# Two-layer transformer trunk with three gated attention branches and an MLP

A Trainium2 kernel in Tile, and a series of changes to it. Each change is traced through the code, then its result is given.

The kernel runs two layers over 512 tokens. Each layer has a top-k masked attention A, a local and strided attention B and a windowed attention C with sinks, whose outputs are mixed under tanh gates, followed by a squared-ReLU MLP. Matmul operands are split into `hi` and `lo` parts by `nc.scalar` and `nc.vector`, multiplied on `nc.tensor` into eight PSUM banks (tags `g`, `l`, `t`, `o`) and evacuated to SBUF. The stages are Python generators whose yields mark points at which they can be interleaved. Working tiles come from tagged slots of pool `sb`, among them 17 arena slots of 4 KiB; constants lie in `cp`, and the residual passes between layers through DRAM tiles in `dr`. The framework derives all semaphores from tile accesses and frees a slot after the last access to its tile.

## The kernel

This version passes the check below.

~~~python
import math
from fractions import Fraction
from contextlib import ExitStack
import numpy as np
import concourse.bacc as _bacc
import concourse.bass as bass
import concourse.tile as tile
from concourse import mybir
from concourse._compat import with_exitstack
from concourse.bass_utils import run_bass_kernel_spmd
from concourse.masks import make_identity
F32 = mybir.dt.float32
F32R = mybir.dt.float32r
BF16 = mybir.dt.bfloat16
I32 = mybir.dt.int32
AF = mybir.ActivationFunctionType
ALU = mybir.AluOpType
P = 128
T = 512
NT = 4
D = 1024
NK = 8
HD = 64
DEPTH = 2
EPS = 1e-6
NEG = -1.0e30
TAKEN = -3.0e38
TOPK = 128
SC = 0.125
OFF_A, OFF_IQ, OFF_IK = 0, 512, 1024
OFF_BQ, OFF_BK, OFF_BV = 1096, 1864, 2632
OFF_CQ, OFF_CK = 3400, 3912
OFF_G = 4168
def f32(ap):
    return ap.bitcast(F32)
class Trunk:
    def __init__(self, ctx, tc, ins, out, dbg=None):
        self.tc, self.nc, self.ins, self.out = tc, tc.nc, ins, out
        self.dbg = dbg or {}
        pool = lambda n, **kw: ctx.enter_context(tc.tile_pool(name=n, **kw))
        self.cp = pool("cp", bufs=1)
        self.sb = pool("sb", bufs=2)
        self.ps = pool("ps", bufs=2, space=bass.MemoryType.PSUM)
        self.dr = pool("dr", bufs=1, space=bass.MemoryType.DRAM)
        self.n = 0
    def uid(self, s):
        self.n += 1
        return f"{s}_{self.n}"
    BUFS = dict(a=17, raw=2, hi=5, lo=5, t=6, sg=3, pt=3, lg=3, st=24, mb=3)
    def st(self, shape, tag, dt=F32, bufs=None):
        return self.sb.tile(shape, dt, tag=tag, name=self.uid(tag), bufs=bufs or self.BUFS[tag])
    def arena(self, shape, dt=F32R):
        return self.st(shape, "a", dt)
    def psum(self, shape, tag):
        return self.ps.tile(shape, F32, tag=tag, name=self.uid("ps" + tag),
                            bufs=dict(g=3, l=2, t=2, o=1)[tag])
    def dump(self, name, ap):
        if name in self.dbg:
            self.nc.sync.dma_start(self.dbg[name], ap)
    def consts(self):
        nc, cp = self.nc, self.cp
        self.ident = cp.tile([P, P], F32, name="ident")
        make_identity(nc, self.ident)
        w = self.st([P, 4, P], "t")
        nc.gpsimd.memset(w, 0.0)
        le, gt, ge, d16 = (w[:, i, :] for i in range(4))
        tri = lambda o, pat, cm, base: nc.gpsimd.affine_select(
            out=o, in_=o, pattern=[[pat, P]], compare_op=ALU.is_ge, fill=NEG,
            base=base, channel_multiplier=cm)
        tri(le, -1, 1, 0)
        tri(gt, 1, -1, -1)
        tri(ge, 1, -1, 0)
        it = self.st([P, P], "t", I32)
        nc.gpsimd.iota(it, pattern=[[-1, P]], base=P, channel_multiplier=1)
        nc.vector.tensor_scalar(it, it, 3, None, op0=ALU.bitwise_and)
        nc.vector.tensor_copy(d16, it)
        nc.vector.tensor_scalar(d16, d16, 0.5, NEG, op0=ALU.is_gt, op1=ALU.mult)
        tri(d16, -1, 1, 0)
        self.m_le = cp.tile([P, P], BF16, name="m_le")
        nc.vector.tensor_copy(self.m_le, le)
        self.m_c = cp.tile([P, 2, P], BF16, name="m_c")
        self.m_b0 = cp.tile([P, 2, P], BF16, name="m_b0")
        self.m_b1 = cp.tile([P, 2, P], BF16, name="m_b1")
        for m, x, y in ((self.m_c, gt, le), (self.m_b0, ge, le), (self.m_b1, le, d16)):
            nc.vector.tensor_copy(m[:, 0, :], x)
            nc.vector.tensor_copy(m[:, 1, :], y)
        self.mhalf = cp.tile([P, 1], F32, name="mhalf")
        nc.gpsimd.memset(self.mhalf, -0.5)
        sel = cp.tile([4, 2, P], F32, name="sel")
        nc.gpsimd.memset(sel, 1.0)
        for pr in range(2):
            s2 = sel[:, pr, :]
            nc.gpsimd.affine_select(out=s2, in_=s2, pattern=[[1, P]], compare_op=ALU.is_ge,
                                    fill=0.0, base=pr * P, channel_multiplier=-64)
            nc.gpsimd.affine_select(out=s2, in_=s2, pattern=[[-1, P]], compare_op=ALU.is_ge,
                                    fill=0.0, base=63 - pr * P, channel_multiplier=64)
        self.sel = cp.tile([4, 2, P], F32R, name="selr")
        nc.vector.tensor_copy(self.sel, sel)
    def rope_tables(self):
        nc, cp = self.nc, self.cp
        pos = cp.tile([P, NT], I32, name="pos")
        nc.sync.dma_start(pos, self.ins["positions"].rearrange("o (b p) -> p (o b)", p=P))
        posf = cp.tile([P, NT], F32, name="posf")
        nc.vector.tensor_copy(posf, pos)
        inv = cp.tile([P, 32], F32, name="inv")
        vals = (10000.0 ** (-np.arange(32) / 32)).astype(np.float32)
        for i in range(32):
            nc.gpsimd.memset(inv[:, i : i + 1], float(vals[i]))
        n = NT * 32
        ft = lambda: self.st([P, n], "t")
        v = nc.vector
        ang = cp.tile([P, n], F32, name="ang")
        for b in range(NT):
            v.tensor_scalar(ang[:, b * 32 : b * 32 + 32], inv, posf[:, b : b + 1], None, op0=ALU.mult)
        whole = cp.tile([P, n], I32, name="whole")
        v.tensor_copy(whole, ang)
        wf = cp.tile([P, n], F32, name="wf")
        v.tensor_copy(wf, whole)
        s3 = cp.tile([P, n], F32, name="s3")
        v.tensor_tensor(s3, ang, wf, op=ALU.subtract)
        v.tensor_scalar(s3, s3, float(np.float32(1 / (2 * math.pi))), None, op0=ALU.mult)
        s1 = cp.tile([P, n], F32, name="s1")
        s2 = cp.tile([P, n], F32, name="s2")
        inv2pi = Fraction(INV_2PI_NUM, 1 << 160)
        for j in range(4):
            c = (inv2pi * (1 << (8 * j))) % 1
            c1 = Fraction(int(c * (1 << 12)), 1 << 12)
            c2 = Fraction(int((c - c1) * (1 << 24)), 1 << 24)
            c3 = c - c1 - c2
            pi = self.st([P, n], "t", I32)
            if j == 0:
                v.tensor_scalar(pi, whole, 255, None, op0=ALU.bitwise_and)
            elif j < 3:
                v.tensor_scalar(pi, whole, 8 * j, 255, op0=ALU.arith_shift_right, op1=ALU.bitwise_and)
            else:
                v.tensor_scalar(pi, whole, 24, None, op0=ALU.arith_shift_right)
            pf = ft()
            v.tensor_copy(pf, pi)
            if j == 0:
                v.tensor_scalar(s1, pf, float(c1), None, op0=ALU.mult)
                v.tensor_scalar(s2, pf, float(c2), None, op0=ALU.mult)
            else:
                v.scalar_tensor_tensor(s1, pf, float(c1), s1, op0=ALU.mult, op1=ALU.add)
                v.scalar_tensor_tensor(s2, pf, float(c2), s2, op0=ALU.mult, op1=ALU.add)
            v.scalar_tensor_tensor(s3, pf, float(c3), s3, op0=ALU.mult, op1=ALU.add)
        def frac(x):
            xi = self.st([P, n], "t", I32)
            v.tensor_copy(xi, x)
            xf = ft()
            v.tensor_copy(xf, xi)
            v.tensor_tensor(x, x, xf, op=ALU.subtract)
        def wrap(x):
            g = ft()
            v.tensor_scalar(g, x, 0.5, None, op0=ALU.is_gt)
            v.tensor_tensor(x, x, g, op=ALU.subtract)
            g = ft()
            v.tensor_scalar(g, x, -0.5, None, op0=ALU.is_lt)
            v.tensor_tensor(x, x, g, op=ALU.add)
        frac(s1)
        wrap(s1)
        v.tensor_tensor(s2, s2, s3, op=ALU.add)
        v.tensor_tensor(s1, s1, s2, op=ALU.add)
        wrap(s1)
        self.cos = cp.tile([P, NT, 64], F32, name="cos")
        self.sin = cp.tile([P, NT, 64], F32, name="sin")
        two_pi = float(np.nextafter(np.float32(2 * math.pi), np.float32(0)))
        s1v = s1.rearrange("p (b d) -> p b d", d=32)
        nc.scalar.activation(self.sin[:, :, 32:64], s1v, AF.Sin, scale=two_pi)
        nc.vector.tensor_scalar(self.sin[:, :, 0:32], self.sin[:, :, 32:64], -1.0, None, op0=ALU.mult)
        v.tensor_scalar(s1, s1, 0.25, None, op0=ALU.add)
        wrap(s1)
        for h in range(2):
            nc.scalar.activation(self.cos[:, :, h * 32 : h * 32 + 32], s1v, AF.Sin, scale=two_pi)
    def norm(self, h, gb):
        nc = self.nc
        ss = self.st([P, 1], "st")
        junk = self.arena([P, D], F32)
        nc.scalar.activation(junk, h, AF.Square, accum_out=ss)
        ms = self.st([P, 1], "st")
        nc.vector.tensor_scalar(ms, ss, 1.0 / D, EPS, op0=ALU.mult, op1=ALU.add)
        rs = self.st([P, 1], "st")
        nc.gpsimd.tensor_tensor(rs, ms, self.mhalf, op=ALU.pow)
        u = junk
        nc.vector.scalar_tensor_tensor(u, h, rs, gb, op0=ALU.mult, op1=ALU.mult)
        return u
    def gain(self, ap):
        gb = self.arena([P, D], F32)
        self.nc.sync.dma_start(gb, ap.partition_broadcast(P))
        return gb
    def norm_T(self, h, gb, tb, uT):
        nc = self.nc
        u = self.norm(h, gb)
        for half in range(2):
            ps = self.psum([P, 4, P], "t")
            for i in range(4):
                k = half * 4 + i
                nc.tensor.transpose(ps[:, i, :], u[:, k * P : (k + 1) * P], self.ident)
            hi = uT["hi"][:, half * 4 : half * 4 + 4, tb * P : (tb + 1) * P]
            lo = uT["lo"][:, half * 4 : half * 4 + 4, tb * P : (tb + 1) * P]
            nc.scalar.copy(hi, ps)
            nc.vector.tensor_tensor(lo, ps, f32(hi), op=ALU.subtract)
    def load(self, parts, width):
        nc = self.nc
        raw = self.st([P, 1024], "raw")
        for dst, src in parts:
            nc.sync.dma_start(dst(raw), src)
        hi = self.st([P, 1024], "hi", F32R)
        lo = self.st([P, 1024], "lo", F32R)
        nc.scalar.copy(hi[:, :width], raw[:, :width])
        nc.vector.tensor_tensor(lo[:, :width], raw[:, :width], f32(hi[:, :width]), op=ALU.subtract)
        return hi, lo
    def load_chunk(self, w, k0, nk, cols):
        n = sum(c for _, c in cols)
        out = []
        for k in range(k0, k0 + nk, 2):
            parts = []
            off = 0
            for c0, c in cols:
                def dst(raw, off=off, c=c):
                    return raw[:, : 2 * n].rearrange("p (k n) -> p k n", k=2)[:, :, off : off + c]
                parts.append((dst, w[k * P : (k + 2) * P, c0 : c0 + c].rearrange("(k p) n -> p k n", p=P)))
                off += c
            hi, lo = self.load(parts, 2 * n)
            for i in range(2):
                out.append((hi[:, i * n : (i + 1) * n], lo[:, i * n : (i + 1) * n]))
        return out
    def mm3(self, out, lhs, rhs, start, stop):
        nc = self.nc
        (lh, ll), (rh, rl) = lhs, rhs
        nc.tensor.matmul(out, lh, rh, start=start, stop=False)
        nc.tensor.matmul(out, lh, rl, start=False, stop=False)
        nc.tensor.matmul(out, ll, rh, start=False, stop=stop)
    def gemm_tok(self, uT, w, cols, tbs, evac):
        n = sum(c for _, c in cols)
        wk = self.load_chunk(w, 0, NK, cols)
        for tb in tbs:
            ps = self.psum([P, T], "g")
            for k in range(NK):
                lhs = tuple(uT[x][:, k, tb * P : (tb + 1) * P] for x in ("hi", "lo"))
                self.mm3(ps[:, :n], lhs, wk[k], k == 0, k == NK - 1)
            evac(tb, ps)
            yield
    def rope(self, src, tb, nh, dup=1):
        nc = self.nc
        x = src.rearrange("p (h two d) -> p h two d", two=2, d=32)
        c = self.cos[:, tb : tb + 1, :].to_broadcast([P, nh, 64])
        s = self.sin[:, tb : tb + 1, :].rearrange("p o (two d) -> p o two d", two=2).to_broadcast([P, nh, 2, 32])
        t1 = self.st([P, T], "t")
        t2 = self.st([P, T], "t")
        v1 = t1[:, : nh * 64].rearrange("p (h d) -> p h d", d=64)
        v2 = t2[:, : nh * 64].rearrange("p (h two d) -> p h two d", two=2, d=32)
        nc.vector.tensor_tensor(v1, src.rearrange("p (h d) -> p h d", d=64), c, op=ALU.mult)
        nc.vector.tensor_tensor(v2, x[:, :, ::-1, :], s, op=ALU.mult)
        v2 = t2[:, : nh * 64].rearrange("p (h d) -> p h d", d=64)
        if dup == 1:
            nc.vector.tensor_tensor(v1, v1, v2, op=ALU.add)
            return t1
        o = self.st([P, T], "t")
        ov = o[:, : nh * dup * 64].rearrange("p (h e d) -> p h e d", e=dup, d=64)
        nc.vector.tensor_tensor(
            ov, v1.unsqueeze(2).to_broadcast([P, nh, dup, 64]),
            v2.unsqueeze(2).to_broadcast([P, nh, dup, 64]), op=ALU.add)
        return o
    def transposes(self, src, n):
        ps = self.psum([P, 4, P], "t")
        for i in range(n):
            self.nc.tensor.transpose(ps[:, i, :], src[:, i * P : (i + 1) * P], self.ident)
        return ps
    def stack_q(self, roped, nh):
        nc = self.nc
        q = self.arena([P, 8, P])[:, :nh, :]
        np_ = nh // 2
        ps = self.transposes(roped, np_)
        for e in range(2):
            src = ps[e * 64 : e * 64 + 64, :np_, :]
            hi = q[0:64, e::2, :]
            nc.scalar.copy(hi, src)
            nc.vector.tensor_tensor(q[64:128, e::2, :], src, f32(hi), op=ALU.subtract)
        return q
    def dup_k(self, roped, n, tb, dst):
        nc = self.nc
        ps = self.transposes(roped, n)
        for i in range(n):
            hi = dst[i][:, 0, tb * P : (tb + 1) * P]
            nc.scalar.copy(hi, ps[:, i, :])
            nc.vector.tensor_tensor(dst[i][:, 1, tb * P : (tb + 1) * P], ps[:, i, :], f32(hi), op=ALU.subtract)
    def stack_v(self, src, dst):
        nc = self.nc
        nc.scalar.copy(dst[:, 0:64], src)
        nc.vector.tensor_tensor(dst[:, 64:128], src, f32(dst[:, 0:64]), op=ALU.subtract)
    def qk(self, out, q, k, c0, n):
        nc = self.nc
        nc.tensor.matmul(out, q, k[:, 0, c0 : c0 + n], start=True, stop=False)
        nc.tensor.matmul(out, q, k[:, 1, c0 : c0 + n], start=False, stop=True)
    def softmax(self, ps_list, masks, n, init=None, sink=None, normalize=True):
        nc = self.nc
        nh = len(ps_list)
        lg = self.st([P, 1024], "lg")
        nm = self.st([P, 4], "st")
        den = self.st([P, 4], "st")
        for i, ps in enumerate(ps_list):
            li = lg[:, i * n : (i + 1) * n]
            nc.vector.tensor_tensor_reduce(
                out=li, in0=ps, in1=masks[i], scale=-SC, scalar=init[i] if init else 3.0e38,
                op0=ALU.add, op1=ALU.min, accum_out=nm[:, i : i + 1])
        for i in range(nh):
            li = lg[:, i * n : (i + 1) * n]
            nc.scalar.activation(li, li, AF.Exp, bias=nm[:, i : i + 1], scale=-1.0, accum_out=den[:, i : i + 1])
        if sink is not None:
            es = self.st([P, 4], "st")
            nc.vector.tensor_tensor(es[:, :nh], sink, nm[:, :nh], op=ALU.add)
            nc.scalar.activation(es[:, :nh], es[:, :nh], AF.Exp)
            nc.vector.tensor_tensor(den[:, :nh], den[:, :nh], es[:, :nh], op=ALU.add)
        if normalize:
            rd = self.st([P, 4], "st")
            nc.vector.reciprocal(rd[:, :nh], den[:, :nh])
            for i in range(nh):
                li = lg[:, i * n : (i + 1) * n]
                nc.vector.tensor_scalar(li, li, rd[:, i : i + 1], None, op0=ALU.mult)
        return lg, nm, den
    def split_pt(self, ps, n):
        nc = self.nc
        pt = self.st([P, 2, T], "pt", F32R)
        nc.scalar.copy(pt[:, 0, :n], ps)
        nc.vector.tensor_tensor(pt[:, 1, :n], ps, f32(pt[:, 0, :n]), op=ALU.subtract)
        return pt
    def av_shared(self, pts, vs, n):
        nc = self.nc
        ps = self.psum([P, T], "o")
        for i, (pt, v) in enumerate(zip(pts, vs)):
            nc.tensor.matmul(ps[:, :n], v, pt[:, 0, :n], start=i == 0, stop=False)
            nc.tensor.matmul(ps[:, :n], v, pt[:, 1, :n], start=False, stop=i == len(pts) - 1)
        return ps
    def put_o(self, ps, heads, qb, oT):
        nc = self.nc
        n = len(heads) * P
        t = self.st([P, T], "t")
        nc.scalar.copy(t[0:64, :n], ps[64:128, :n])
        for i, hd in enumerate(heads):
            o = oT(hd // 2)[(hd % 2) * 64 : (hd % 2) * 64 + 64, qb * P : (qb + 1) * P]
            nc.vector.tensor_tensor(o, ps[0:64, i * P : (i + 1) * P], t[0:64, i * P : (i + 1) * P], op=ALU.add)
    def idx_project(self, uT, w):
        self.iq = {}
        def ev(tb, ps):
            self.iq[tb] = self.stack_q(self.rope(ps, tb, 8), 8)
        yield from self.gemm_tok(uT, w, [(OFF_IQ, 512)], range(1, NT), ev)
    def small_project(self, uT, w, l):
        nc = self.nc
        self.ikd = self.arena([P, 2, T])
        self.ckd = [self.arena([P, 2, T]) for _ in range(2)]
        self.cv = self.arena([P, NT, 2, P])
        self.iw = {}
        def ev(tb, ps):
            sq = self.st([P, 64], "st64", bufs=4)
            ss = self.st([P, 1], "st")
            nc.scalar.activation(sq, ps[:, 0:64], AF.Square, accum_out=ss)
            ms = self.st([P, 1], "st")
            nc.vector.tensor_scalar(ms, ss, 1.0 / HD, EPS, op0=ALU.mult, op1=ALU.add)
            rs = self.st([P, 1], "st")
            nc.gpsimd.tensor_tensor(rs, ms, self.mhalf, op=ALU.pow)
            ikn = self.st([P, 64], "st64", bufs=4)
            nc.vector.scalar_tensor_tensor(ikn, ps[:, 0:64], rs, self.ikg[l], op0=ALU.mult, op1=ALU.mult)
            iw = self.st([P, 8], "iw", bufs=8)
            nc.vector.tensor_scalar(iw, ps[:, 64:72], float(np.float32(8 ** -0.5)), None, op0=ALU.mult)
            self.iw[tb] = iw
            self.dup_k(self.rope(ikn, tb, 1, dup=2), 1, tb, [self.ikd])
            self.dup_k(self.rope(ps[:, 72:200], tb, 2, dup=2), 2, tb, self.ckd)
            for g in range(2):
                self.stack_v(ps[:, 200 + 64 * g : 264 + 64 * g], self.cv[:, tb, g, :])
        yield from self.gemm_tok(uT, w, [(OFF_IK, 72), (OFF_CK, 256)], range(NT), ev)
    def idx_score(self):
        nc = self.nc
        self.score = {}
        a2, a1 = self.arena([P, D], F32), self.arena([P, D], F32)
        accs = {3: a2[:, 0:T], 2: a1[:, 0:T], 1: a2[:, T:D]}
        for qb in (3, 2, 1):
            n = (qb + 1) * P
            acc = accs[qb]
            for h in range(8):
                ps = self.psum([P, T], "l")
                self.qk(ps[:, :n], self.iq[qb][:, h, :], self.ikd, 0, n)
                rel = self.st([P, T], "t")
                nc.scalar.activation(rel[:, :n], ps[:, :n], AF.Relu, scale=SC)
                wcol = self.iw[qb][:, h : h + 1]
                if h == 0:
                    nc.vector.tensor_scalar(acc[:, :n], rel[:, :n], wcol, None, op0=ALU.mult)
                else:
                    nc.vector.scalar_tensor_tensor(acc[:, :n], rel[:, :n], wcol, acc[:, :n], op0=ALU.mult, op1=ALU.add)
                yield
            dg = acc[:, qb * P : n]
            nc.vector.tensor_tensor(dg, dg, self.m_le, op=ALU.add)
            self.score[qb] = acc
            self.dump(f"score{qb}", acc)
            yield
    def topk(self):
        nc = self.nc
        self.mask_a = {0: self.m_le}
        for qb in (1, 2, 3):
            n = (qb + 1) * P
            acc = self.score[qb]
            for r in range(TOPK // 8):
                m8 = self.st([P, 8], "m8", bufs=4)
                nc.vector.max(out=m8, in_=acc[:, :n])
                nc.vector.match_replace(out=acc[:, :n], in_to_replace=m8, in_values=acc[:, :n], imm_value=TAKEN)
                yield
            mb = self.st([P, T], "mb", BF16)
            nc.vector.tensor_scalar(mb[:, :n], acc[:, :n], -2.0e38, NEG, op0=ALU.is_gt, op1=ALU.mult)
            self.mask_a[qb] = mb
            yield
    def a_project(self, uT, w):
        self.aq = {}
        self.akd = self.arena([P, 2, T])
        self.av = self.arena([P, NT, P])
        def ev(tb, ps):
            self.stack_v(ps[:, 448:512], self.av[:, tb, :])
            r = self.rope(ps[:, :448], tb, 7)
            self.aq[tb] = self.stack_q(r, 6)
            k2 = self.st([P, T], "t")
            self.nc.vector.tensor_copy(
                k2[:, :P].rearrange("p (e d) -> p e d", e=2),
                r[:, 384:448].unsqueeze(1).to_broadcast([P, 2, 64]))
            self.dup_k(k2, 1, tb, [self.akd])
        yield from self.gemm_tok(uT, w, [(OFF_A, 512)], range(NT), ev)
    def a_attend(self):
        nc = self.nc
        self.oA = [self.arena([P, 2, T], F32), self.arena([P, 2, T], F32)]
        oT = lambda p: self.oA[p // 2][:, p % 2, :]
        for qb in range(NT):
            n = (qb + 1) * P
            for h0 in (0, 3):
                lgs = []
                for hs in ((h0, h0 + 1), (h0 + 2,)):
                    pss = []
                    for h in hs:
                        ps = self.psum([P, T], "l")
                        self.qk(ps[:, :n], self.aq[qb][:, h, :], self.akd, 0, n)
                        pss.append(ps[:, :n])
                    lg, _, _ = self.softmax(pss, [self.mask_a[qb][:, :n]] * len(hs), n)
                    lgs += [lg[:, i * n : (i + 1) * n] for i in range(len(hs))]
                    yield
                pts = []
                for sb in range(qb + 1):
                    ps = self.psum([P, 4, P], "t")
                    for i in range(3):
                        nc.tensor.transpose(ps[:, i, :], lgs[i][:, sb * P : (sb + 1) * P], self.ident)
                    pts.append(self.split_pt(ps.rearrange("p h q -> p (h q)")[:, : 3 * P], 3 * P))
                    yield
                ps = self.av_shared(pts, [self.av[:, sb, :] for sb in range(qb + 1)], 3 * P)
                self.put_o(ps, [h0, h0 + 1, h0 + 2], qb, oT)
                yield
    def c_project(self, uT, w):
        self.cq = {}
        def ev(tb, ps):
            self.cq[tb] = self.stack_q(self.rope(ps, tb, 8), 8)
        yield from self.gemm_tok(uT, w, [(OFF_CQ, 512)], range(NT), ev)
    def c_attend(self, l):
        nc = self.nc
        self.oC = [self.arena([P, 2, T], F32), self.arena([P, 2, T], F32)]
        oT = lambda p: self.oC[p // 2][:, p % 2, :]
        for qb in range(NT):
            b0 = max(qb - 1, 0)
            nb = qb - b0 + 1
            n = nb * P
            mask = self.m_c.rearrange("p b c -> p (b c)")[:, 2 * P - n :]
            for g in range(2):
                pss = []
                for i in range(4):
                    if i % 2 == 0:
                        ps = self.psum([P, T], "l")
                    o = ps[:, (i % 2) * 256 : (i % 2) * 256 + n]
                    self.qk(o, self.cq[qb][:, 4 * g + i, :], self.ckd[g], b0 * P, n)
                    pss.append(o)
                lg, _, _ = self.softmax(
                    pss, [mask] * 4, n,
                    init=[self.nsink[l][:, 4 * g + i : 4 * g + i + 1] for i in range(4)],
                    sink=self.sink[l][:, 4 * g : 4 * g + 4])
                yield
                pts = []
                for sb in range(nb):
                    ps = self.psum([P, 4, P], "t")
                    for i in range(4):
                        nc.tensor.transpose(ps[:, i, :], lg[:, i * n + sb * P : i * n + (sb + 1) * P], self.ident)
                    pts.append(self.split_pt(ps.rearrange("p h q -> p (h q)"), T))
                    yield
                ps = self.av_shared(pts, [self.cv[:, b0 + sb, g, :] for sb in range(nb)], T)
                self.put_o(ps, [4 * g + i for i in range(4)], qb, oT)
                yield
    def b_alloc(self):
        self.stat_n = self.st([P, 2, NT, 4], "bst", bufs=6)
        self.stat_c = self.st([P, 2, NT, 4], "bst", bufs=6)
    def b_project(self, uT, w, pr):
        nc = self.nc
        res = {}
        for which, off in (("q", OFF_BQ), ("k", OFF_BK), ("v", OFF_BV)):
            cols = [(off + g * 256 + pr * P, P) for g in range(3)]
            if which != "v":
                dst = [self.arena([P, 2, T]) for _ in range(3)]
                res[which] = dst
                def ev(tb, ps, dst=dst):
                    r = self.rope(ps[:, :384], tb, 6)
                    pt = self.transposes(r, 3)
                    s = slice(tb * P, (tb + 1) * P)
                    nc.scalar.copy(dst[0][:, 0, s], pt[:, 0, :])
                    nc.vector.tensor_tensor(dst[0][:, 1, s], pt[:, 0, :], f32(dst[0][:, 0, s]), op=ALU.subtract)
                    for g in (1, 2):
                        src = pt[:, g, :].rearrange("p (j r) -> p r j", r=4)
                        hi, lo = (dst[g][:, x, :].rearrange("p (r j) -> p r j", r=4)[:, :, tb * 32 : tb * 32 + 32]
                                  for x in (0, 1))
                        nc.scalar.copy(hi, src)
                        nc.vector.tensor_tensor(lo, src, f32(hi), op=ALU.subtract)
            else:
                v0 = self.arena([P, 2, NT, P])
                raw = self.arena([P, NT, 256], F32)
                res["v0"] = v0
                def ev(tb, ps, v0=v0, raw=raw):
                    nc.scalar.copy(v0[:, 0, tb, :], ps[:, 0:P])
                    nc.vector.tensor_tensor(v0[:, 1, tb, :], ps[:, 0:P], f32(v0[:, 0, tb, :]), op=ALU.subtract)
                    t = self.st([P, T], "t")
                    nc.scalar.copy(t[:, :256], ps[:, P:384])
                    nc.sync.dma_start(raw[tb * 32 : tb * 32 + 32, :, :], t[:, :256])
            yield from self.gemm_tok(uT, w, cols, range(NT), ev)
        vh = self.arena([P, NT, 256])
        vl = self.arena([P, NT, 256])
        nc.scalar.copy(vh, raw)
        nc.vector.tensor_tensor(vl, raw, f32(vh), op=ALU.subtract)
        res["v1"] = (vh, vl)
        self.b[pr] = res
        yield
    def b_attend(self, pr):
        nc = self.nc
        r = self.b[pr]
        ob = self.arena([P, 2, T], F32)
        o0, o1 = ob[:, 0, :], ob[:, 1, :]
        self.ob[pr] = (o0, o1)
        for e in range(2):
            j = 2 * pr + e
            ep = slice(e * 64, e * 64 + 64)
            q = lambda g, s: tuple(r["q"][g][ep, x, s] for x in (0, 1))
            k = lambda g, s: tuple(r["k"][g][ep, x, s] for x in (0, 1))
            for kind in range(2):
                po = self.psum([P, T], "o")
                for b2 in range(2):
                    pss, masks, nbs = [], [], []
                    ps = self.psum([P, T], "l")
                    for i in range(2):
                        b = 2 * b2 + i
                        s = slice(b * P, (b + 1) * P)
                        if kind == 0:
                            b0 = max(b - 1, 0)
                            n = (b - b0 + 1) * P
                            o = ps[:, i * 256 : i * 256 + n]
                            self.mm3(o, q(0, s), k(0, slice(b0 * P, (b + 1) * P)), True, True)
                            m = self.m_b0
                        else:
                            n = 256
                            o = ps[:, i * 256 : i * 256 + n]
                            for g in (1, 2):
                                self.mm3(o[:, (g - 1) * P : g * P], q(g, s), k(g, s), True, True)
                            m = self.m_b1
                        pss.append(o)
                        masks.append(m.rearrange("p b c -> p (b c)")[:, 256 - n :])
                        nbs.append(n // P)
                    st = self.stat_n if kind == 0 else self.stat_c
                    lg = self.st([P, 1024], "lg")
                    for i in range(2):
                        b = 2 * b2 + i
                        li = lg[:, i * 256 : i * 256 + nbs[i] * P]
                        nc.vector.tensor_tensor_reduce(
                            out=li, in0=pss[i], in1=masks[i], scale=-SC, scalar=3.0e38,
                            op0=ALU.add, op1=ALU.min, accum_out=st[:, 0, b, j : j + 1])
                    for i in range(2):
                        b = 2 * b2 + i
                        li = lg[:, i * 256 : i * 256 + nbs[i] * P]
                        nc.scalar.activation(li, li, AF.Exp, bias=st[:, 0, b, j : j + 1], scale=-1.0,
                                             accum_out=st[:, 1, b, j : j + 1])
                    yield
                    pt = self.psum([P, 4, P], "t")
                    c = 0
                    where = []
                    for i in range(2):
                        for x in range(nbs[i]):
                            nc.tensor.transpose(pt[:, c, :], lg[:, i * 256 + x * P : i * 256 + (x + 1) * P], self.ident)
                            where.append((i, x, c))
                            c += 1
                    pp = self.split_pt(pt.rearrange("p h q -> p (h q)")[:, : c * P], c * P)
                    yield
                    for i, x, c in where:
                        b = 2 * b2 + i
                        s = slice(b * P, (b + 1) * P)
                        if kind == 0:
                            kb = b - nbs[i] + 1 + x
                            v = tuple(r["v0"][:, y, kb, e * 64 : e * 64 + 64] for y in (0, 1))
                        else:
                            v = tuple(vv[:, b, x * P + e * 64 : x * P + e * 64 + 64] for vv in r["v1"])
                        rhs = tuple(pp[:, y, c * P : (c + 1) * P] for y in (0, 1))
                        self.mm3(po[0:64, s], v, rhs, x == 0, x == nbs[i] - 1)
                    yield
                nc.scalar.copy((o0, o1)[kind][ep, :], po[0:64, :])
                yield
    def b_merge(self):
        nc = self.nc
        v = nc.vector
        cn = self.st([P, 2, NT, 4], "bst", bufs=6)
        for b in range(NT):
            src = self.stat_c[b * 32 : b * 32 + 32, :, :, :].rearrange("p s r j -> p r s j")
            t = self.st([32, NT, 2, 4], "bt", bufs=4)
            v.tensor_copy(t, src)
            nc.sync.dma_start(cn[:, :, b, :], t)
        nm0, d0 = self.stat_n[:, 0], self.stat_n[:, 1]
        nm1, d1 = cn[:, 0], cn[:, 1]
        s16 = lambda: self.st([P, NT, 4], "s16", bufs=12)
        nM = s16()
        v.tensor_tensor(nM, nm0, nm1, op=ALU.min)
        es = []
        for nm in (nm0, nm1):
            e = s16()
            v.tensor_tensor(e, nM, nm, op=ALU.subtract)
            nc.scalar.activation(e, e, AF.Exp)
            es.append(e)
        a, b_ = s16(), s16()
        v.tensor_tensor(a, es[0], d0, op=ALU.mult)
        v.tensor_tensor(b_, es[1], d1, op=ALU.mult)
        v.tensor_tensor(a, a, b_, op=ALU.add)
        rd = s16()
        v.reciprocal(rd, a)
        rows = []
        for e in es:
            v.tensor_tensor(e, e, rd, op=ALU.mult)
            ps = self.psum([P, 4, P], "t")
            for b in range(NT):
                nc.tensor.transpose(ps[0:4, b, :], e[:, b, :], self.ident)
            w = self.st([P, 2, T], "pt", F32R)[0:4]
            pf = ps.rearrange("p b q -> p (b q)")[0:4, :]
            nc.scalar.copy(w[:, 0, :], pf)
            v.tensor_tensor(w[:, 1, :], pf, f32(w[:, 0, :]), op=ALU.subtract)
            rows.append(w)
        yield
        self.oB = self.arena([P, 2, T], F32)
        for pr in range(2):
            o0, o1 = self.ob[pr]
            bc = []
            for w in rows:
                ps = self.psum([P, T], "l")
                nc.tensor.matmul(ps, self.sel[:, pr, :], w[:, 0, :], start=True, stop=False)
                nc.tensor.matmul(ps, self.sel[:, pr, :], w[:, 1, :], start=False, stop=True)
                bc.append(ps)
            t = self.st([P, T], "t")
            v.tensor_tensor(t, o0, bc[0], op=ALU.mult)
            t2 = self.st([P, T], "t")
            v.tensor_tensor(t2.rearrange("p (j r) -> p j r", r=4),
                            bc[1].rearrange("p (j r) -> p j r", r=4),
                            o1.rearrange("p (r j) -> p j r", r=4), op=ALU.mult)
            v.tensor_tensor(self.oB[:, pr, :], t, t2, op=ALU.add)
            yield
    def split_o(self):
        nc = self.nc
        self.dump("oA0", self.oA[0]); self.dump("oA1", self.oA[1])
        self.dump("oB", self.oB)
        self.dump("oC0", self.oC[0]); self.dump("oC1", self.oC[1])
        out = []
        for t, n in ((self.oA[0], 2), (self.oA[1], 1), (self.oB, 2), (self.oC[0], 2), (self.oC[1], 2)):
            for i in range(n):
                s = self.arena([P, 2, T])
                nc.scalar.copy(s[:, 0, :], t[:, i, :])
                nc.vector.tensor_tensor(s[:, 1, :], t[:, i, :], f32(s[:, 0, :]), op=ALU.subtract)
                out.append((s[:, 0, :], s[:, 1, :]))
        self.os = (out[0:3], out[3:5], out[5:9])
    def gates(self, uT, w, f, sgs):
        nc = self.nc
        wk = self.load_chunk(w, 0, NK, [(OFF_G + i * D + f * P, P) for i in range(3)])
        for i in range(3):
            ps = self.psum([P, T], "g")
            for k in range(NK):
                lhs = tuple(x[:, i * P : (i + 1) * P] for x in wk[k])
                self.mm3(ps, lhs, (uT["hi"][:, k, :], uT["lo"][:, k, :]), k == 0, k == NK - 1)
            sg = self.st([P, T], "sg")
            nc.scalar.activation(sg, ps, AF.Tanh, scale=0.5)
            sgs.append(sg)
            yield
    def branches(self, l, f, sgs):
        nc = self.nc
        ins = self.ins
        wa, wb, wc = ins["w_a"][l], ins["w_b"][l], ins["w_c"][l]
        fs = slice(f * P, (f + 1) * P)
        kk = lambda w: w[:, fs].rearrange("(k p) n -> p k n", p=P)
        v3 = lambda raw, a, n: raw[:, a * P : (a + n) * P].rearrange("p (k n) -> p k n", n=P)
        h1 = self.load([(lambda r: v3(r, 0, 3), kk(wa)), (lambda r: v3(r, 3, 2), kk(wb))], 5 * P)
        h2 = self.load([(lambda r: v3(r, 0, 4), kk(wc))], 4 * P)
        acc = None
        for i, (ws, a, os_) in enumerate(((h1, 0, self.os[0]), (h1, 3, self.os[1]), (h2, 0, self.os[2]))):
            ps = self.psum([P, T], "g")
            for k, o in enumerate(os_):
                lhs = tuple(x[:, (a + k) * P : (a + k + 1) * P] for x in ws)
                self.mm3(ps, lhs, o, k == 0, k == len(os_) - 1)
            nc.vector.scalar_tensor_tensor(sgs[i], sgs[i], 1.0, ps, op0=ALU.add, op1=ALU.mult)
            if i:
                nc.vector.tensor_tensor(sgs[0], sgs[0], sgs[i], op=ALU.add)
        m = self.arena([P, 2, T])
        nc.scalar.activation(m[:, 0, :], sgs[0], AF.Copy, scale=0.5)
        nc.vector.scalar_tensor_tensor(m[:, 1, :], sgs[0], 0.5, f32(m[:, 0, :]), op0=ALU.mult, op1=ALU.subtract)
        self.m.append((m[:, 0, :], m[:, 1, :]))
        yield
    def out_project(self, l, done):
        nc = self.nc
        for c in range(2):
            wk = self.load_chunk(self.ins["w_o"][l], 0, NK, [(c * T, T)])
            for tb in range(NT):
                s = slice(tb * P, (tb + 1) * P)
                ps = self.psum([P, T], "g")
                for k in range(NK):
                    self.mm3(ps, tuple(x[:, s] for x in self.m[k]), wk[k], k == 0, k == NK - 1)
                hc = self.h[tb][:, c * T : (c + 1) * T]
                nc.vector.tensor_tensor(hc, hc, ps, op=ALU.add)
                if c == 1:
                    done(tb)
                yield
    def mlp(self, l, uT, done):
        nc = self.nc
        acts = {}
        def up(c):
            wk = self.load_chunk(self.ins["w_up"][l], 0, NK, [(c * T, T)])
            for i in range(4):
                ps = self.psum([P, T], "g")
                for k in range(NK):
                    lhs = tuple(x[:, i * P : (i + 1) * P] for x in wk[k])
                    self.mm3(ps, lhs, (uT["hi"][:, k, :], uT["lo"][:, k, :]), k == 0, k == NK - 1)
                r = self.st([P, T], "t")
                nc.scalar.activation(r, ps, AF.Relu)
                nc.scalar.activation(r, r, AF.Square)
                a = self.arena([P, 2, T])
                nc.scalar.copy(a[:, 0, :], r)
                nc.vector.tensor_tensor(a[:, 1, :], r, f32(a[:, 0, :]), op=ALU.subtract)
                acts[c * 4 + i] = (a[:, 0, :], a[:, 1, :])
                yield
        def down(qd):
            for c in range(2):
                wk = self.load_chunk(self.ins["w_down"][l], qd * NK, NK, [(c * T, T)])
                for tb in range(NT):
                    s = slice(tb * P, (tb + 1) * P)
                    ps = self.psum([P, T], "g")
                    for k in range(NK):
                        self.mm3(ps, tuple(x[:, s] for x in acts[qd * NK + k]), wk[k], k == 0, k == NK - 1)
                    hc = self.h[tb][:, c * T : (c + 1) * T]
                    nc.vector.tensor_tensor(hc, hc, ps, op=ALU.add)
                    if c == 1 and qd == 3:
                        done(tb)
                    yield
        for qd in range(4):
            yield from up(2 * qd)
            yield from up(2 * qd + 1)
            yield from down(qd)
    def new_uT(self):
        return {x: self.sb.tile([P, NK, T], F32R, tag="uT" + x, name=self.uid("uT"), bufs=1) for x in ("hi", "lo")}
    def params(self):
        nc, cp = self.nc, self.cp
        self.ikg, self.sink, self.nsink = [], [], []
        for l in range(DEPTH):
            g = cp.tile([P, 64], F32, name=f"ikg{l}")
            nc.sync.dma_start(g, self.ins["idx_k_norm"][l].partition_broadcast(P))
            s = cp.tile([P, 8], F32, name=f"sink{l}")
            nc.sync.dma_start(s, self.ins["sinks"][l].partition_broadcast(P))
            ns = cp.tile([P, 8], F32, name=f"nsink{l}")
            nc.vector.tensor_scalar(ns, s, -1.0, None, op0=ALU.mult)
            self.ikg.append(g)
            self.sink.append(s)
            self.nsink.append(ns)
def run(gen):
    for _ in gen:
        pass
def weave(main, fill, ratio):
    acc = 0.0
    for _ in fill:
        acc += ratio
        while acc >= 1.0:
            acc -= 1.0
            if next(main, StopIteration) is StopIteration:
                acc = -1e9
    run(main)
def spread(main, fill, n_main):
    fl = list(fill) if not hasattr(fill, "__next__") else fill
    for _ in main:
        for _ in range(n_main):
            next(fl, None)
    run(fl)
def build(tr):
    nc, ins = tr.nc, tr.ins
    tr.consts()
    tr.params()
    tr.rope_tables()
    x = ins["x"]
    gb = tr.gain(ins["attn_norm"][0])
    uT = tr.new_uT()
    for tb in range(NT):
        h = tr.arena([P, D], F32)
        nc.sync.dma_start(h, x[0, tb * P : (tb + 1) * P, :])
        tr.norm_T(h, gb, tb, uT)
    hd = [x[0, tb * P : (tb + 1) * P, :] for tb in range(NT)]
    for l in range(DEPTH):
        w = ins["w_in"][l]
        tr.b, tr.ob, tr.m = {}, {}, []
        tr.b_alloc()
        run(tr.idx_project(uT, w))
        run(tr.small_project(uT, w, l))
        run(tr.idx_score())
        tk = tr.topk()
        spread(tr.c_project(uT, w), tk, 3)
        run(tr.c_attend(l))
        run(tr.a_project(uT, w))
        run(tr.b_project(uT, w, 0))
        run(tr.a_attend())
        run(tr.b_attend(0))
        run(tr.b_project(uT, w, 1))
        run(tr.b_attend(1))
        run(tr.b_merge())
        tr.split_o()
        for f in range(NK):
            sgs = []
            run(tr.gates(uT, w, f, sgs))
            run(tr.branches(l, f, sgs))
        gb = tr.gain(ins["mlp_norm"][l])
        uT = tr.new_uT()
        tr.h = []
        for tb in range(NT):
            h = tr.arena([P, D], F32)
            nc.sync.dma_start(h, hd[tb])
            tr.h.append(h)
        run(tr.out_project(l, lambda tb: tr.norm_T(tr.h[tb], gb, tb, uT)))
        if l + 1 < DEPTH:
            gb2 = tr.gain(ins["attn_norm"][l + 1])
            uT2 = tr.new_uT()
            hd = [tr.dr.tile([P, D], F32, name=f"h_{l}_{tb}") for tb in range(NT)]
            def done(tb):
                tr.norm_T(tr.h[tb], gb2, tb, uT2)
                nc.sync.dma_start(hd[tb], tr.h[tb])
        else:
            gb2 = tr.gain(ins["final_norm"])
            uT2 = None
            def done(tb):
                u = tr.norm(tr.h[tb], gb2)
                nc.sync.dma_start(tr.out[0, tb * P : (tb + 1) * P, :], u)
        run(tr.mlp(l, uT, done))
        uT = uT2
INV_2PI_NUM = 232605209918111709774537830547806037080859518310
@with_exitstack
def tile_trunk(ctx: ExitStack, tc: tile.TileContext, *args, dbg=None):
    ins = dict(zip(_INS, args[:-1]))
    build(Trunk(ctx, tc, ins, args[-1], dbg))
_INS = ["x", "positions", "attn_norm", "w_in", "idx_k_norm", "sinks", "w_a", "w_b", "w_c", "w_o",
        "mlp_norm", "w_up", "w_down", "final_norm"]
_OUT = (1, T, D)
def kernel(**inputs):
    nc = _bacc.Bacc("TRN2", target_bir_lowering=False, num_devices=1)
    arrays, args = {}, []
    for name in _INS:
        a = np.ascontiguousarray(inputs[name])
        arrays[f"in_{name}_dram"] = a
        args.append(nc.dram_tensor(f"in_{name}_dram", a.shape, mybir.dt.from_np(a.dtype), kind="ExternalInput").ap())
    out = nc.dram_tensor("out_0_dram", _OUT, F32, kind="ExternalOutput").ap()
    with tile.TileContext(nc) as tc:
        tile_trunk(tc, *args, out)
    if not nc.is_finalized():
        nc.finalize()
    r = run_bass_kernel_spmd(nc, [arrays], core_ids=[0])
    return r.results[0]["out_0_dram"]
~~~

## The check

Each version is built for the chip and then run in the instruction-level simulator with its race detector on. The run must end, and the outputs must be finite and agree with the reference within bounds. A version can fail by a data race (a PSUM bank conflict among them), a semaphore race, a deadlock, NaN or inf, wrong values, a read of memory that it has not written, or a refusal by the build. The simulator fills memory that was never written with NaN and refuses most reads of bytes that still belong to an earlier tile. Tile gives a tile its slot at its first write; tiles of one tag take their slots in the order in which the code first writes them, while other ready work may be reordered; a deadlock over slots is found when the kernel is built.

## Change 1, to the kernel above

~~~diff
--- before.py
+++ after.py
@@ -1,6 +1,7 @@
 import math
 from fractions import Fraction
 from contextlib import ExitStack
+from itertools import chain
 import numpy as np
 import concourse.bacc as _bacc
 import concourse.bass as bass
@@ -109,18 +110,18 @@
         n = NT * 32
         ft = lambda: self.st([P, n], "t")
         v = nc.vector
-        ang = cp.tile([P, n], F32, name="ang")
+        ang = self.arena([P, n], F32)
         for b in range(NT):
             v.tensor_scalar(ang[:, b * 32 : b * 32 + 32], inv, posf[:, b : b + 1], None, op0=ALU.mult)
-        whole = cp.tile([P, n], I32, name="whole")
+        whole = self.arena([P, n], I32)
         v.tensor_copy(whole, ang)
-        wf = cp.tile([P, n], F32, name="wf")
+        wf = self.arena([P, n], F32)
         v.tensor_copy(wf, whole)
-        s3 = cp.tile([P, n], F32, name="s3")
+        s3 = self.arena([P, n], F32)
         v.tensor_tensor(s3, ang, wf, op=ALU.subtract)
         v.tensor_scalar(s3, s3, float(np.float32(1 / (2 * math.pi))), None, op0=ALU.mult)
-        s1 = cp.tile([P, n], F32, name="s1")
-        s2 = cp.tile([P, n], F32, name="s2")
+        s1 = self.arena([P, n], F32)
+        s2 = self.arena([P, n], F32)
         inv2pi = Fraction(INV_2PI_NUM, 1 << 160)
         for j in range(4):
             c = (inv2pi * (1 << (8 * j))) % 1
@@ -199,7 +200,7 @@
             lo = uT["lo"][:, half * 4 : half * 4 + 4, tb * P : (tb + 1) * P]
             nc.scalar.copy(hi, ps)
             nc.vector.tensor_tensor(lo, ps, f32(hi), op=ALU.subtract)
-    def load(self, parts, width):
+    def load(self, parts, width, lo_eng=None):
         nc = self.nc
         raw = self.st([P, 1024], "raw")
         for dst, src in parts:
@@ -675,7 +676,9 @@
                 self.mm3(ps, lhs, (uT["hi"][:, k, :], uT["lo"][:, k, :]), k == 0, k == NK - 1)
             sg = self.st([P, T], "sg")
             nc.scalar.activation(sg, ps, AF.Tanh, scale=0.5)
-            sgs.append(sg)
+            d = self.dr.tile([P, T], F32, name=self.uid("sgd"))
+            nc.sync.dma_start(d, sg)
+            sgs.append(d)
             yield
     def branches(self, l, f, sgs):
         nc = self.nc
@@ -686,7 +689,11 @@
         v3 = lambda raw, a, n: raw[:, a * P : (a + n) * P].rearrange("p (k n) -> p k n", n=P)
         h1 = self.load([(lambda r: v3(r, 0, 3), kk(wa)), (lambda r: v3(r, 3, 2), kk(wb))], 5 * P)
         h2 = self.load([(lambda r: v3(r, 0, 4), kk(wc))], 4 * P)
-        acc = None
+        sgd, sgs = sgs, []
+        for d in sgd:
+            t = self.st([P, T], "sg")
+            nc.sync.dma_start(t, d)
+            sgs.append(t)
         for i, (ws, a, os_) in enumerate(((h1, 0, self.os[0]), (h1, 3, self.os[1]), (h2, 0, self.os[2]))):
             ps = self.psum([P, T], "g")
             for k, o in enumerate(os_):
~~~

The change sends each gate tile through a DRAM tile `d` that `branches` reloads into tag `sg`, moves six temporaries of `rope_tables` into the arena, and adds an unused parameter and import. Two things are to be checked: whether three `sg` slots suffice for both the stored and the reloaded tiles, and whether the six temporaries keep their arena slots until their last reads.

Tag `sg` is written in two places. For each `f`, `gates` writes three tiles, and each has one reader, `nc.sync.dma_start(d, sg)`, which needs no further slot of the tag, so the three slots come free one by one. `branches` then writes three tiles `t`, each loaded from a `d` of unique name after the store into that `d` has completed. The three `t` are live together; their last readers need only `ps` and an arena slot for `m`. The next `gates` tiles follow in the tag's order. The peak is three live tiles in three slots, and none waits for a later one.

The six temporaries are the first users of tag `a`, 512 bytes each in 4 KiB slots. A slot is released after the last access; for `s1` that is the second `self.cos` activation, through `s1v`. `rope_tables` writes no other arena tile, so nothing it does waits for these slots. Behind them come `gb` and four pairs of `h` and `junk`, 15 tiles in all against 17 slots, before `idx_project` writes its first. Both places hold.

Verdict: it passes the check.

Result: the version passed the check.

## Change 2, on top of change 1

~~~diff
--- before.py
+++ after.py
@@ -1,7 +1,6 @@
 import math
 from fractions import Fraction
 from contextlib import ExitStack
-from itertools import chain
 import numpy as np
 import concourse.bacc as _bacc
 import concourse.bass as bass
@@ -47,7 +46,7 @@
     def uid(self, s):
         self.n += 1
         return f"{s}_{self.n}"
-    BUFS = dict(a=17, raw=2, hi=5, lo=5, t=6, sg=3, pt=3, lg=3, st=24, mb=3)
+    BUFS = dict(a=17, raw=2, hi=5, lo=5, t=6, sg=4, pt=3, lg=3, st=24, mb=3)
     def st(self, shape, tag, dt=F32, bufs=None):
         return self.sb.tile(shape, dt, tag=tag, name=self.uid(tag), bufs=bufs or self.BUFS[tag])
     def arena(self, shape, dt=F32R):
@@ -208,9 +207,9 @@
         hi = self.st([P, 1024], "hi", F32R)
         lo = self.st([P, 1024], "lo", F32R)
         nc.scalar.copy(hi[:, :width], raw[:, :width])
-        nc.vector.tensor_tensor(lo[:, :width], raw[:, :width], f32(hi[:, :width]), op=ALU.subtract)
+        (lo_eng or nc.vector).tensor_tensor(lo[:, :width], raw[:, :width], f32(hi[:, :width]), op=ALU.subtract)
         return hi, lo
-    def load_chunk(self, w, k0, nk, cols):
+    def load_chunk(self, w, k0, nk, cols, lo_eng=None):
         n = sum(c for _, c in cols)
         out = []
         for k in range(k0, k0 + nk, 2):
@@ -221,7 +220,7 @@
                     return raw[:, : 2 * n].rearrange("p (k n) -> p k n", k=2)[:, :, off : off + c]
                 parts.append((dst, w[k * P : (k + 2) * P, c0 : c0 + c].rearrange("(k p) n -> p k n", p=P)))
                 off += c
-            hi, lo = self.load(parts, 2 * n)
+            hi, lo = self.load(parts, 2 * n, lo_eng)
             for i in range(2):
                 out.append((hi[:, i * n : (i + 1) * n], lo[:, i * n : (i + 1) * n]))
         return out
@@ -254,7 +253,7 @@
         nc.vector.tensor_tensor(v2, x[:, :, ::-1, :], s, op=ALU.mult)
         v2 = t2[:, : nh * 64].rearrange("p (h d) -> p h d", d=64)
         if dup == 1:
-            nc.vector.tensor_tensor(v1, v1, v2, op=ALU.add)
+            nc.gpsimd.tensor_tensor(v1, v1, v2, op=ALU.add)
             return t1
         o = self.st([P, T], "t")
         ov = o[:, : nh * dup * 64].rearrange("p (h e d) -> p h e d", e=dup, d=64)
@@ -668,7 +667,7 @@
         self.os = (out[0:3], out[3:5], out[5:9])
     def gates(self, uT, w, f, sgs):
         nc = self.nc
-        wk = self.load_chunk(w, 0, NK, [(OFF_G + i * D + f * P, P) for i in range(3)])
+        wk = self.load_chunk(w, 0, NK, [(OFF_G + i * D + f * P, P) for i in range(3)], nc.gpsimd)
         for i in range(3):
             ps = self.psum([P, T], "g")
             for k in range(NK):
@@ -676,9 +675,7 @@
                 self.mm3(ps, lhs, (uT["hi"][:, k, :], uT["lo"][:, k, :]), k == 0, k == NK - 1)
             sg = self.st([P, T], "sg")
             nc.scalar.activation(sg, ps, AF.Tanh, scale=0.5)
-            d = self.dr.tile([P, T], F32, name=self.uid("sgd"))
-            nc.sync.dma_start(d, sg)
-            sgs.append(d)
+            sgs.append(sg)
             yield
     def branches(self, l, f, sgs):
         nc = self.nc
@@ -689,11 +686,7 @@
         v3 = lambda raw, a, n: raw[:, a * P : (a + n) * P].rearrange("p (k n) -> p k n", n=P)
         h1 = self.load([(lambda r: v3(r, 0, 3), kk(wa)), (lambda r: v3(r, 3, 2), kk(wb))], 5 * P)
         h2 = self.load([(lambda r: v3(r, 0, 4), kk(wc))], 4 * P)
-        sgd, sgs = sgs, []
-        for d in sgd:
-            t = self.st([P, T], "sg")
-            nc.sync.dma_start(t, d)
-            sgs.append(t)
+        acc = None
         for i, (ws, a, os_) in enumerate(((h1, 0, self.os[0]), (h1, 3, self.os[1]), (h2, 0, self.os[2]))):
             ps = self.psum([P, T], "g")
             for k, o in enumerate(os_):
~~~

The change keeps the gate tiles in SBUF again, raises `sg` to 4, and moves the `lo` subtraction of the gate weights and the `dup == 1` add of `rope` to `nc.gpsimd`. Two things are to be checked: whether every operand of the moved instructions lies in SBUF, and whether all pools together still fit a partition with the fourth `sg` slot.

`load` now runs `(lo_eng or nc.vector).tensor_tensor(...)`, and only `gates` passes `nc.gpsimd`. Its operands `lo`, `raw` and `hi` are tiles of pool `sb`. In `rope` the two multiplications, which can read `src` from PSUM, stay on `nc.vector`. The moved add touches only `v1` and `v2`, views of `t1` and `t2` under tag `t`, also in `sb`. The Trainium skill, page "GPSIMD Engine Reference", gives GPSIMD no access to PSUM, and no moved operand lies there. The add is in place, element by element, and the framework's semaphores order it against its writers and readers. The first place holds.

With four `sg` slots of 2 KiB, `sb` takes 199.125 KiB per partition. `cp` no longer holds the six 512-byte temporaries of `rope_tables`, which take arena slots, so it needs 7264 bytes, 7.09 KiB. Together that is 206.22 KiB. The kernel at the top, which builds, needs 197.125 KiB in `sb` and 10336 bytes, 10.09 KiB, in `cp`, 207.22 KiB in all. The pools fit, and the three gate tiles of one `f` have four slots.

Verdict: it passes the check.

Result: the version passed the check.

## Change 3, to the kernel above

~~~diff
--- before.py
+++ after.py
@@ -686,7 +686,11 @@
         v3 = lambda raw, a, n: raw[:, a * P : (a + n) * P].rearrange("p (k n) -> p k n", n=P)
         h1 = self.load([(lambda r: v3(r, 0, 3), kk(wa)), (lambda r: v3(r, 3, 2), kk(wb))], 5 * P)
         h2 = self.load([(lambda r: v3(r, 0, 4), kk(wc))], 4 * P)
-        acc = None
+        sgd, sgs = sgs, []
+        for d in sgd:
+            t = self.st([P, T], "sg")
+            nc.sync.dma_start(t, d)
+            sgs.append(t)
         for i, (ws, a, os_) in enumerate(((h1, 0, self.os[0]), (h1, 3, self.os[1]), (h2, 0, self.os[2]))):
             ps = self.psum([P, T], "g")
             for k, o in enumerate(os_):
~~~

The change makes `branches` copy each tile of `sgs` by DMA into a new tile of tag `sg` and work on the copies, while `gates` still appends its SBUF tiles. Two things are to be checked: whether each copy `t` can get one of the three `sg` slots before its DMA must run, and whether the later vector instructions use only the copies.

`gates` writes three tiles of tag `sg` and appends them, and `BUFS` gives that tag three slots, so after the third `AF.Tanh` all are taken. Each gate tile has one later reader, the `nc.sync.dma_start(t, d)` that copies it. The first copy writes a new tile `t`, which needs a slot of the same tag at that write. A slot frees only after a gate tile's last read. The first gate tile waits for the first copy, the second for the second copy and the third for the third, and copies two and three come behind the first in the tag's order. The first copy waits for one of those three slots. Three are held, a fourth is needed, and every release lies behind the instruction that waits. The circle closes in the first call of `branches`.

`sgd, sgs = sgs, []` rebinds the name, so the vector instructions do use only the copies. They therefore wait too: the three `ps` of `branches` keep the three `g` banks, and the next `gates` gets none. The build ends in a deadlock.

Verdict: it deadlocks.

Result: the version deadlocked.

~~~text
DeadlockException: Deadlock detected!
Tile sg_881_4241 (needed by I-4242, InstDMACopy from kernel.py::692) is waiting for a slot of tag 'sg' of pool 'sb' (bufs=3); all of that tag's slots are held by sg_870_4172, sg_872_4199, sg_874_4226.
Tile psg_900_4317 (needed by I-4318, InstMatmult from kernel.py::230) is waiting for a slot of tag 'g' of pool 'ps' (bufs=3); all of that tag's slots are held by psg_884_4247, psg_885_4258, psg_886_4267.
Tile raw_922_4463 (needed by I-4464, InstDMACopy from kernel.py::206) is waiting for a slot of tag 'raw' of pool 'sb' (bufs=2); all of that tag's slots are held by raw_909_4405, raw_919_4455.
[cut]
~~~

## Change 4, to the kernel above

~~~diff
--- before.py
+++ after.py
@@ -46,7 +46,7 @@
     def uid(self, s):
         self.n += 1
         return f"{s}_{self.n}"
-    BUFS = dict(a=17, raw=2, hi=5, lo=5, t=6, sg=3, pt=3, lg=3, st=24, mb=3)
+    BUFS = dict(a=17, raw=2, hi=5, lo=5, t=6, sg=4, pt=3, lg=3, st=24, mb=3)
     def st(self, shape, tag, dt=F32, bufs=None):
         return self.sb.tile(shape, dt, tag=tag, name=self.uid(tag), bufs=bufs or self.BUFS[tag])
     def arena(self, shape, dt=F32R):
~~~

The change raises the number of slots of tag `sg` from 3 to 4 and alters nothing else. Two things are to be checked: whether each tile in `sgs` keeps its slot until the last read in `branches`, and whether the `cp` and `sb` pools together fit the usable bytes of an SBUF partition with one more `[P, T]` slot.

For each `f`, `gates` writes three tiles of tag `sg`, and `branches` reads and rewrites them in place; `sgs[0]` is last read by the two instructions that fill `m`. A slot is released only after the last access, and at most three tiles are live per `f`, so four slots cannot cut one short. The first place holds.

Per partition, pool `sb` adds up as follows. Tag `a` takes 17 × 4 = 68 KiB. `raw`, `hi` and `lo` take 12 × 4 = 48, `pt` and `lg` 6 × 4 = 24, `t` and `sg` now 10 × 2 = 20, `uThi` and `uTlo` 32, `mb` 3. The small tags `st`, `st64`, `iw`, `m8`, `bst`, `bt` and `s16`, rounded up to 32 bytes, take 4224 bytes. The total is 199.125 KiB. `cp` holds 10336 bytes, 10.09 KiB, including six 512-byte temporaries of `rope_tables`. The sum is 209.22 KiB. The Trainium skill, page "SBUF — State Buffer", leaves about 208 KiB usable after the DMA scratch. Pool `sb` does not fit, and the build refuses it.

Verdict: the build refuses it.

Result: the version was refused by the build.

~~~text
ValueError: Not enough space for pool "sb" with 199.125 kb per partition, max_allocated=0 in MemoryType.SB. There was 197.75 kb per partition left
  Pool allocated at kernel.py:40
  line 860, in kernel: tile_trunk(tc, *args, out)
~~~

## Change 5, on top of change 1

~~~diff
--- before.py
+++ after.py
@@ -208,9 +208,9 @@
         hi = self.st([P, 1024], "hi", F32R)
         lo = self.st([P, 1024], "lo", F32R)
         nc.scalar.copy(hi[:, :width], raw[:, :width])
-        nc.vector.tensor_tensor(lo[:, :width], raw[:, :width], f32(hi[:, :width]), op=ALU.subtract)
+        (lo_eng or nc.vector).tensor_tensor(lo[:, :width], raw[:, :width], f32(hi[:, :width]), op=ALU.subtract)
         return hi, lo
-    def load_chunk(self, w, k0, nk, cols):
+    def load_chunk(self, w, k0, nk, cols, lo_eng=None):
         n = sum(c for _, c in cols)
         out = []
         for k in range(k0, k0 + nk, 2):
@@ -221,7 +221,7 @@
                     return raw[:, : 2 * n].rearrange("p (k n) -> p k n", k=2)[:, :, off : off + c]
                 parts.append((dst, w[k * P : (k + 2) * P, c0 : c0 + c].rearrange("(k p) n -> p k n", p=P)))
                 off += c
-            hi, lo = self.load(parts, 2 * n)
+            hi, lo = self.load(parts, 2 * n, lo_eng)
             for i in range(2):
                 out.append((hi[:, i * n : (i + 1) * n], lo[:, i * n : (i + 1) * n]))
         return out
@@ -254,7 +254,7 @@
         nc.vector.tensor_tensor(v2, x[:, :, ::-1, :], s, op=ALU.mult)
         v2 = t2[:, : nh * 64].rearrange("p (h d) -> p h d", d=64)
         if dup == 1:
-            nc.vector.tensor_tensor(v1, v1, v2, op=ALU.add)
+            nc.gpsimd.tensor_tensor(v1, v1, v2, op=ALU.add)
             return t1
         o = self.st([P, T], "t")
         ov = o[:, : nh * dup * 64].rearrange("p (h e d) -> p h e d", e=dup, d=64)
@@ -668,7 +668,7 @@
         self.os = (out[0:3], out[3:5], out[5:9])
     def gates(self, uT, w, f, sgs):
         nc = self.nc
-        wk = self.load_chunk(w, 0, NK, [(OFF_G + i * D + f * P, P) for i in range(3)])
+        wk = self.load_chunk(w, 0, NK, [(OFF_G + i * D + f * P, P) for i in range(3)], nc.gpsimd)
         for i in range(3):
             ps = self.psum([P, T], "g")
             for k in range(NK):
@@ -774,21 +774,10 @@
 def run(gen):
     for _ in gen:
         pass
-def weave(main, fill, ratio):
-    acc = 0.0
-    for _ in fill:
-        acc += ratio
-        while acc >= 1.0:
-            acc -= 1.0
-            if next(main, StopIteration) is StopIteration:
-                acc = -1e9
-    run(main)
-def spread(main, fill, n_main):
-    fl = list(fill) if not hasattr(fill, "__next__") else fill
-    for _ in main:
-        for _ in range(n_main):
-            next(fl, None)
-    run(fl)
+def merge(*streams):
+    order = sorted(((i + 0.5) / n, j) for j, (_, n) in enumerate(streams) for i in range(n))
+    for _, j in order:
+        next(streams[j][0], None)
 def build(tr):
     nc, ins = tr.nc, tr.ins
     tr.consts()
@@ -806,24 +795,25 @@
         w = ins["w_in"][l]
         tr.b, tr.ob, tr.m = {}, {}, []
         tr.b_alloc()
+        sgs = [[] for _ in range(NK)]
+        gt = chain(*[tr.gates(uT, w, f, sgs[f]) for f in range(NK)])
         run(tr.idx_project(uT, w))
         run(tr.small_project(uT, w, l))
-        run(tr.idx_score())
+        merge((tr.idx_score(), 28), (tr.c_project(uT, w), 5))
         tk = tr.topk()
-        spread(tr.c_project(uT, w), tk, 3)
-        run(tr.c_attend(l))
+        merge((tr.c_attend(l), 31), (gt, 9), (tk, 20))
+        merge((tr.b_project(uT, w, 0), 14), (tk, 10))
+        merge((tr.b_attend(0), 29), (tk, 21), (gt, 6))
+        run(tk)
+        merge((tr.b_project(uT, w, 1), 14))
+        merge((tr.b_attend(1), 29), (gt, 3))
+        run(tr.b_merge())
         run(tr.a_project(uT, w))
-        run(tr.b_project(uT, w, 0))
-        run(tr.a_attend())
-        run(tr.b_attend(0))
-        run(tr.b_project(uT, w, 1))
-        run(tr.b_attend(1))
-        run(tr.b_merge())
+        merge((tr.a_attend(), 45), (gt, 6))
+        run(gt)
         tr.split_o()
         for f in range(NK):
-            sgs = []
-            run(tr.gates(uT, w, f, sgs))
-            run(tr.branches(l, f, sgs))
+            run(tr.branches(l, f, sgs[f]))
         gb = tr.gain(ins["mlp_norm"][l])
         uT = tr.new_uT()
         tr.h = []
~~~

The change moves the gate weights' `lo` subtraction and the `dup == 1` add of `rope` to `nc.gpsimd`, and reorders each layer with `merge`, interleaving `gates` and `topk` with other stages. Two things are to be checked: whether the arena tiles live at each point of the new order fit 17 slots, and whether each generator has produced what later stages read.

Arena tiles are counted in code order. `idx_project` and `small_project` leave three `iq`, `ikd`, two `ckd` and `cv`, 7 in all. The first `merge` adds two score tiles and four `cq`, 13. When it ends, `iq` and `ikd` are dead, so `c_attend` with two `oC` has 11. After it the two score tiles and two `oC` remain, and ten tiles of `b_project` make 14; `raw` then dies and `ob` takes its place. The second B pass starts from two `oC` and one `ob` and peaks at 13. After `b_merge` three tiles remain; `akd`, `av`, four `aq` and two `oA` make 11. `gates` and `topk` take no arena tile, and from `split_o` on the arena tiles are as before.

Each `merge` count, those of `tk` and `gt` aside, is the stream's yields plus one: 27, 4, 30, 13, 28 and 44 against 28, 5, 31, 14, 29 and 45. `topk` gets all 51 steps before `a_attend` reads `mask_a`. `gt` gets 9 + 6 + 3 + 6 = 24, each share a multiple of the three steps of a `gates` call, so no call is left holding its `hi` and `lo` tiles, and each gate tile goes to its own DRAM tile, freeing its `sg` slot. The operands of the instructions moved to `nc.gpsimd` are all tiles of `sb`, none in PSUM. Both places hold.

Verdict: it passes the check.

Result: the version passed the check.

## Change 6, to the kernel above

~~~diff
--- before.py
+++ after.py
@@ -1,6 +1,7 @@
 import math
 from fractions import Fraction
 from contextlib import ExitStack
+from itertools import chain
 import numpy as np
 import concourse.bacc as _bacc
 import concourse.bass as bass
@@ -46,7 +47,7 @@
     def uid(self, s):
         self.n += 1
         return f"{s}_{self.n}"
-    BUFS = dict(a=17, raw=2, hi=5, lo=5, t=6, sg=3, pt=3, lg=3, st=24, mb=3)
+    BUFS = dict(a=17, raw=2, hi=5, lo=5, t=6, sg=4, pt=3, lg=3, st=24, mb=3)
     def st(self, shape, tag, dt=F32, bufs=None):
         return self.sb.tile(shape, dt, tag=tag, name=self.uid(tag), bufs=bufs or self.BUFS[tag])
     def arena(self, shape, dt=F32R):
@@ -675,7 +676,9 @@
                 self.mm3(ps, lhs, (uT["hi"][:, k, :], uT["lo"][:, k, :]), k == 0, k == NK - 1)
             sg = self.st([P, T], "sg")
             nc.scalar.activation(sg, ps, AF.Tanh, scale=0.5)
-            sgs.append(sg)
+            d = self.dr.tile([P, T], F32, name=self.uid("sgd"))
+            nc.sync.dma_start(d, sg)
+            sgs.append(d)
             yield
     def branches(self, l, f, sgs):
         nc = self.nc
@@ -686,7 +689,11 @@
         v3 = lambda raw, a, n: raw[:, a * P : (a + n) * P].rearrange("p (k n) -> p k n", n=P)
         h1 = self.load([(lambda r: v3(r, 0, 3), kk(wa)), (lambda r: v3(r, 3, 2), kk(wb))], 5 * P)
         h2 = self.load([(lambda r: v3(r, 0, 4), kk(wc))], 4 * P)
-        acc = None
+        sgd, sgs = sgs, []
+        for d in sgd:
+            t = self.st([P, T], "sg")
+            nc.sync.dma_start(t, d)
+            sgs.append(t)
         for i, (ws, a, os_) in enumerate(((h1, 0, self.os[0]), (h1, 3, self.os[1]), (h2, 0, self.os[2]))):
             ps = self.psum([P, T], "g")
             for k, o in enumerate(os_):
@@ -799,6 +806,8 @@
         w = ins["w_in"][l]
         tr.b, tr.ob, tr.m = {}, {}, []
         tr.b_alloc()
+        sgs = [[] for _ in range(NK)]
+        gt = chain(*[tr.gates(uT, w, f, sgs[f]) for f in range(NK)])
         run(tr.idx_project(uT, w))
         run(tr.small_project(uT, w, l))
         run(tr.idx_score())
@@ -813,10 +822,9 @@
         run(tr.b_attend(1))
         run(tr.b_merge())
         tr.split_o()
+        run(gt)
         for f in range(NK):
-            sgs = []
-            run(tr.gates(uT, w, f, sgs))
-            run(tr.branches(l, f, sgs))
+            run(tr.branches(l, f, sgs[f]))
         gb = tr.gain(ins["mlp_norm"][l])
         uT = tr.new_uT()
         tr.h = []
~~~

The change raises `sg` to 4, passes gate tiles through DRAM tiles that `branches` reloads, and runs all `gates` of a layer through `chain` before the first `branches`. Two things are to be checked: whether each of the layer's DRAM tiles holds its own gate until its reload, and whether the `cp` and `sb` pools fit the usable SBUF partition with the added slot.

Each `d` is named by `self.uid("sgd")`, and `uid` counts up, so the 24 DRAM tiles of a layer have 24 names. Pool `dr` already keeps four `h_{l}_{tb}` alive side by side under distinct names with `bufs=1`. `run(gt)` exhausts the chain, so every `sgs[f]` has its three tiles before the first `branches`, and each reload waits for the store into its `d`. No `sg` slot is held across calls, because the store is the gate tile's last reader. The first place holds.

The fourth `sg` slot adds 2 KiB. In `sb`, the tags `a` (68), `raw`, `hi` and `lo` (48), `pt` and `lg` (24), `t` and `sg` (20), `uThi` and `uTlo` (32) and `mb` (3) make 195 KiB, and the small tags 4.125 KiB more, 199.125 in all. `rope_tables` still takes `ang`, `whole`, `wf`, `s3`, `s1` and `s2` from `cp`, which holds 10336 bytes, 10.09 KiB. Together they need 209.22 KiB of about 208 usable KiB. Pool `sb` does not fit, and the build refuses the version.

Verdict: the build refuses it.

Result: the version was refused by the build.

~~~text
ValueError: Not enough space for pool "sb" with 199.125 kb per partition, max_allocated=0 in MemoryType.SB. There was 197.75 kb per partition left
  Pool allocated at kernel.py:41
  line 868, in kernel: tile_trunk(tc, *args, out)
~~~

## Change 7, on top of change 1

~~~diff
--- before.py
+++ after.py
@@ -47,7 +47,7 @@
     def uid(self, s):
         self.n += 1
         return f"{s}_{self.n}"
-    BUFS = dict(a=17, raw=2, hi=5, lo=5, t=6, sg=3, pt=3, lg=3, st=24, mb=3)
+    BUFS = dict(a=17, raw=2, hi=5, lo=5, t=6, sg=4, pt=3, lg=3, st=24, mb=3)
     def st(self, shape, tag, dt=F32, bufs=None):
         return self.sb.tile(shape, dt, tag=tag, name=self.uid(tag), bufs=bufs or self.BUFS[tag])
     def arena(self, shape, dt=F32R):
@@ -200,7 +200,7 @@
             lo = uT["lo"][:, half * 4 : half * 4 + 4, tb * P : (tb + 1) * P]
             nc.scalar.copy(hi, ps)
             nc.vector.tensor_tensor(lo, ps, f32(hi), op=ALU.subtract)
-    def load(self, parts, width, lo_eng=None):
+    def load(self, parts, width):
         nc = self.nc
         raw = self.st([P, 1024], "raw")
         for dst, src in parts:
@@ -806,6 +806,8 @@
         w = ins["w_in"][l]
         tr.b, tr.ob, tr.m = {}, {}, []
         tr.b_alloc()
+        sgs = [[] for _ in range(NK)]
+        gt = chain(*[tr.gates(uT, w, f, sgs[f]) for f in range(NK)])
         run(tr.idx_project(uT, w))
         run(tr.small_project(uT, w, l))
         run(tr.idx_score())
@@ -820,10 +822,9 @@
         run(tr.b_attend(1))
         run(tr.b_merge())
         tr.split_o()
+        run(gt)
         for f in range(NK):
-            sgs = []
-            run(tr.gates(uT, w, f, sgs))
-            run(tr.branches(l, f, sgs))
+            run(tr.branches(l, f, sgs[f]))
         gb = tr.gain(ins["mlp_norm"][l])
         uT = tr.new_uT()
         tr.h = []
~~~

The change raises `sg` to 4, drops the unused `lo_eng` parameter, and runs all `gates` of a layer through `chain` before the first `branches`, each gate tile waiting in DRAM. Two things are to be checked: whether the `cp` and `sb` pools fit the usable SBUF partition with the added slot, and whether `sgs[f]` holds three intact DRAM tiles when `branches` reloads them.

Pool `sb` grows by one 2 KiB slot to 199.125 KiB per partition: 195 KiB in `a`, `raw`, `hi`, `lo`, `pt`, `lg`, `t`, `sg`, `uThi`, `uTlo` and `mb`, and 4.125 KiB in the small tags. In the version it starts from, the six 512-byte temporaries of `rope_tables` are arena tiles, so `cp` holds 7264 bytes, 7.09 KiB. The sum is 206.22 KiB. The kernel at the top builds with 197.125 KiB in `sb` and 10.09 KiB in `cp`, 207.22 KiB, so the pools fit. No caller passes `lo_eng`, so dropping it changes nothing.

`chain` runs `gates` for `f` from 0 to 7 into `sgs[0]` to `sgs[7]`, and `run(gt)` exhausts all 24 steps before the first `branches`. Each `d` has its own name through `uid` and its own DRAM storage, and is written once over its whole `[P, T]`. The store is the last reader of its `sg` tile, so 24 gates pass through four slots. Each reload waits for its store, and one call of `branches` needs three tiles `t` at once. Both places hold.

Verdict: it passes the check.

Result: the version passed the check.
